# A change to a kernel

A Trainium2 kernel in raw Bass. Each change is traced through the code before it is run; then its result is given, and at the end why.

## The inputs

From the reference program:

~~~python
D_MODEL = 1024
BATCH = 1
SEQ = 256
DEPTH = 2
DEC_BATCH = 8
DEC_SEQ = 8
PAST_LEN = 256
PAGE_SIZE = 128
MIX_WIDTH = D_MODEL
N_MIXERS = 4
GROUP_WIDTH = MIX_WIDTH // N_MIXERS
HEAD_DIM = 64
ATT_HEADS = GROUP_WIDTH // HEAD_DIM
MOBA_BLOCK = 256
MOBA_TOP_K = 3
QUERY_BLOCK = 128
POOL_WINDOWS = (2, 4, 8, 16)
POOL_GROUP = GROUP_WIDTH // len(POOL_WINDOWS)
POOL_HIST = max(POOL_WINDOWS) - 1
CONV_WIDTH = 31
CONV_HIST = CONV_WIDTH - 1
GMLP_CHUNK = 128
GMLP_HEADS = 4
GMLP_HEAD_DIM = GROUP_WIDTH // GMLP_HEADS
IN_COLS = 3 * GROUP_WIDTH + GROUP_WIDTH + 2 * GROUP_WIDTH + 2 * GROUP_WIDTH
FFN_DIM = ((8 * D_MODEL // 3 + 127) // 128) * 128
RMS_EPS = 1e-6
LN_EPS = 1e-5
kernel_name = 'hymba_moba_pool_conv_gmlp_step'
~~~

The reference program's inputs, by name, type and shape:

~~~text
x_prompt: float32 [1, 256, 1024]
x_sample: float32 [8, 8, 1024]
cache_k: float32 [2, 20, 128, 4, 64]
cache_v: float32 [2, 20, 128, 4, 64]
state_pool: float32 [2, 8, 15, 256]
state_conv: float32 [2, 8, 30, 256]
page_table: int32 [8, 2]
ffn1_norm: float32 [2, 1024]
ffn1_w_gate: float32 [2, 1024, 2816]
ffn1_w_up: float32 [2, 1024, 2816]
ffn1_w_down: float32 [2, 2816, 1024]
mix_norm: float32 [2, 1024]
w_in: float32 [2, 1024, 2048]
q_norm: float32 [2, 64]
k_norm: float32 [2, 64]
pool_w: float32 [2, 4, 64, 64]
pool_scale: float32 [2, 256]
conv_w: float32 [2, 31, 256]
conv_b: float32 [2, 256]
conv_ln_g: float32 [2, 256]
conv_ln_b: float32 [2, 256]
conv_pw: float32 [2, 256, 256]
gate_norm: float32 [2, 256]
spatial_w: float32 [2, 4, 128, 128]
spatial_b: float32 [2, 4, 128]
w_out: float32 [2, 1024, 1024]
ffn2_norm: float32 [2, 1024]
ffn2_w_gate: float32 [2, 1024, 2816]
ffn2_w_up: float32 [2, 1024, 2816]
ffn2_w_down: float32 [2, 2816, 1024]
~~~

## The kernel

This version passes the check below. Parts that the changes do not touch are left out, as marked.

~~~python
from contextlib import ExitStack
import concourse.bass as bass
from concourse import mybir
F32 = mybir.dt.float32
F32R = mybir.dt.float32r
I32 = mybir.dt.int32
ALU = mybir.AluOpType
ACT = mybir.ActivationFunctionType
AX = mybir.AxisListType
P = 128
DEPTH, D_MODEL, FFN = 2, 1024, 2816
SEQ, DEC_B, DEC_T = 256, 8, 8
NS = DEC_B * DEC_T
TOK = SEQ + NS
PAST, PAGE = 256, 128
PAGES = PAST // PAGE
HEADS, HEAD = 4, 64
KEYS = PAST + DEC_T
POOL_HIST, CONV_W, CONV_HIST = 15, 31, 30
RMS_EPS, LN_EPS = 1e-6, 1e-5
SCALE = HEAD ** -0.5
DT = D_MODEL // P
FT = FFN // P
GT = 2
IT_G, IT_D, IT_I, IT_O = FT // 2, DT, 4, 2
BASE_G1 = 0
BASE_D1 = BASE_G1 + IT_G
BASE_I = BASE_D1 + IT_D
BASE_O = BASE_I + IT_I
BASE_G2 = BASE_O + IT_O
BASE_D2 = BASE_G2 + IT_G
ITS = BASE_D2 + IT_D
# ... lines 33 to 39 left out
T_I = T_D1 + DT
T_O = T_I + 16
T_G2 = T_O + DT
T_D2 = T_G2 + 4 * IT_G
TILES = T_D2 + DT
V_QG, V_KG, V_PS, V_CB, V_LG, V_LB, V_GG, V_CW = 0, 1, 2, 4, 6, 8, 10, 12
NV = V_CW + CONV_W * GT
CONSTS = (("ones", P), ("ident", P), ("dist", 3 * P), ("alibi", KEYS), ("newm", 2 * NS), ("bmask", NS),
          ("e8", NS), ("gsel", GT * P), ("tril", P), ("hsum", 4 * 8), ("hrep", 4 * P),
          ("first", GT * (POOL_HIST + 1)), ("window", GT))
NC_ = sum(n for _, n in CONSTS)
SMALLS = 8
STATES = 11
class Signal:
    def __init__(self, sem, per_layer, head=0):
        self.sem, self.per, self.head = sem, per_layer, head
    def at(self, layer, k):
        return layer * self.per + (k + self.head)
def hybrid_decoder(nc, xT, w8, w11, gains, vecs, consts, pool_w, conv_pw, sp_wT, sp_b,
# ... lines 59 to 61 left out
    with ctx:
# ... lines 63 to 94 left out
        vec = sb("vec", [P, DEPTH * NV])
# ... lines 96 to 102 left out
        conv_in = sb("conv_in", [P, GT, CONV_HIST + SEQ + DEC_B * (CONV_HIST + DEC_T)])
        pool_in = sb("pool_in", [P, GT, POOL_HIST + SEQ + DEC_B * (POOL_HIST + DEC_T)])
        conv_y = sb("conv_y", [P, GT, TOK])
# ... lines 106 to 112 left out
        prob = sb("prob", [P, HEADS, 3 * P])
# ... lines 114 to 116 left out
        qk = sb("qk", [P, 4, TOK], at=ffn_region)
# ... lines 118 to 138 left out
        qk_root = tmp[0:8, 2, :]
# ... lines 140 to 144 left out
        at, views = 0, {}
# ... lines 146 to 149 left out
        bank = [ctx.enter_context(nc.psum_tensor(f"bank{i}", [P, 512], F32)) for i in range(8)]
        def sig(name, per_layer, head=0):
            return Signal(ctx.enter_context(nc.semaphore(name)), per_layer, head)
# ... lines 153 to 180 left out
        glu_ok = sig("glu_ok", 4)
        taps = sig("taps", 2 * CONV_W)
        batch_taps = sig("batch_taps", 2 * (CONV_HIST - DEC_T + 1))
        late_taps = sig("late_taps", 2 * DEC_T)
        qk_sq = sig("qk_sq", 4)
        qk_sum = sig("qk_sum", 1)
        qk_rt = sig("qk_rt", 1)
        qk_inv = sig("qk_inv", 1)
        qk_rep = sig("qk_rep", 4)
        qk_ok = sig("qk_ok", 4)
        pads = sig("pads", 6)
        sp_ok = sig("sp_ok", 4)
        sp_rep = sig("sp_rep", 1)
        v_tr = sig("v_tr", 2)
        v_copied = sig("v_copied", 2)
        p_scores = sig("p_scores", 4)
        p_biased = sig("p_biased", 4)
        p_max = sig("p_max", 3)
        p_exp = sig("p_exp", 8)
        p_norm = sig("p_norm", 3)
        p_tr = sig("p_tr", 4)
        p_copied = sig("p_copied", 4)
        p_att = sig("p_att", 2)
        p_att_hi = sig("p_att_hi", 2)
        s_scores = sig("s_scores", 2)
        s_biased = sig("s_biased", 2)
        s_max = sig("s_max", 2)
        s_exp = sig("s_exp", 2)
        s_norm = sig("s_norm", 3)
        s_tr = sig("s_tr", 2)
        s_copied = sig("s_copied", 4)
        s_out = sig("s_out", 2)
# ... lines 213 to 224 left out
        gm_ok = sig("gm_ok", 2)
        gm_hi = sig("gm_hi", 2)
        pool_step = sig("pool_step", 12)
        pool_mm = sig("pool_mm", 2)
        pool_hi = sig("pool_hi", 2)
        cv_mean = sig("cv_mean", 1)
        cv_cent = sig("cv_cent", 2)
        cv_sq = sig("cv_sq", 2)
        cv_var = sig("cv_var", 1)
        cv_rt = sig("cv_rt", 1)
        cv_ln = sig("cv_ln", 3)
        cv_act = sig("cv_act", 2)
        cv_pw = sig("cv_pw", 2)
        cv_hi = sig("cv_hi", 2)
        mix_ok = sig("mix_ok", 9)
        P_TR_BANK = (4, 5, 6, 0)
        MIX_ORDER = ((6, 3), (7, 4), (2, 5), (3, 6), (4, 7), (5, 8), (0, 9), (1, 9))
        def split_tokens(ap2d, width, hist):
            prompt = ap2d[:, 0:hist + SEQ]
            rows = ap2d[:, hist + SEQ:hist + SEQ + DEC_B * width].rearrange("p (b t) -> p b t", b=DEC_B)
            return prompt, rows
        def batch(ap2d):
            return ap2d.rearrange("p (b t) -> p b t", b=DEC_B)
        def hold(engine, sem, value):
            engine.wait_ge(sem, value)
            engine.sem_inc(passed.sem, 1)
        block = ctx.enter_context(nc.Block())
        @block.sync
        def _(sp):
            sp.dma_start(gain[:, :], gains).then_inc(gain_in.sem, 16)
            for n in range(2):
                half = slice(n * DT // 2, (n + 1) * DT // 2)
                sp.dma_start(x[:, half, :], xT[:, half, :]).then_inc(x_in[n].sem, 16)
            def load_slot(L, base, i, j, weights, row, halves):
                sp.wait_ge(split.sem, L * split.per + (base + i) * 4 + j + 1)
                first, count = halves[j]
                src = weights[bass.ds(row, 1), j % 2, :, first * P:(first + count) * P].rearrange("a p n -> (a p) n")
                sp.dma_start(raw[:, j, 0:count * P], src).then_inc(raw_in[j].sem, 16)
            def load(L, base, i, weights, row, halves):
                for j in range(4):
                    load_slot(L, base, i, j, weights, row, halves)
# ... lines 266 to 278 left out
            def load_past(L, b):
                one = bass.ds(L, 1)
                for n in range(PAGES):
                    page = sp.value_load(page_row[0:1, bass.ds(b * PAGES + n, 1)],
                                         min_val=0, max_val=cache_v.shape[1] - 1)
                    at_page = bass.ds(page, 1)
                    sp.dma_start(k_all[:, :, bass.ds(b, 1), n * PAGE:(n + 1) * PAGE].rearrange("p c b t -> p c (b t)"),
                                 cache_kT[one, at_page, :, :, :].rearrange("l a p c t -> (l a p) c t")).then_inc(kv_in.sem, 16)
                    sp.dma_start(v_past[:, bass.ds(b * PAGES + n, 1), :].rearrange("p b t -> p (b t)"),
                                 cache_v[one, at_page, :, :].rearrange("l a p n -> (l a p) n")).then_inc(kv_in.sem, 16)
            def store_states(L):
                layer = bass.ds(L, 1)
                sp.wait_ge(mix_ok.sem, mix_ok.at(L, mix_ok.per))
                sp.dma_start(kT[layer, :, :, :].rearrange("l c p t -> p (l c) t"), qk[:, 1:4:2, :]).then_inc(states_out.sem, 16)
                sp.dma_start(vT[layer, :, :, :].rearrange("l c p t -> p (l c) t"), z_v[:, :, :]).then_inc(states_out.sem, 16)
                sp.dma_start(poolT[layer, :, :, :].rearrange("l c p t -> p (l c) t"), pool_in[:, :, SEQ:SEQ + POOL_HIST]).then_inc(states_out.sem, 16)
                sp.dma_start(convT[layer, :, :, :].rearrange("l c p t -> p (l c) t"), conv_in[:, :, SEQ:SEQ + CONV_HIST]).then_inc(states_out.sem, 16)
                sp.dma_start(gateT[layer, :, :, :].rearrange("l c p t -> p (l c) t"), z_w[:, :, SEQ:TOK]).then_inc(states_out.sem, 16)
                for c in range(GT):
# ... lines 298 to 333 left out
        def _(pool):
            pool.sem_inc(split.sem, 4)
            def split_iteration(L, base, i, halves):
                for j in range(4):
                    count = halves[j][1]
                    pool.wait_ge(split_hi.sem, L * split_hi.per + (base + i) * 4 + j + 1)
                    pool.tensor_tensor(w_lo[:, j, 0:count * P], raw[:, j, 0:count * P],
                                       w_hi[:, j, 0:count * P].bitcast(F32), ALU.subtract).then_inc(split.sem, 1)
            def late_history_taps(L):
                pool.wait_ge(qk_ok.sem, qk_ok.at(L, 4))
                pool.wait_ge(glu_ok.sem, glu_ok.at(L, 4))
                hold(pool, batch_taps.sem, batch_taps.at(L, batch_taps.per))
# ... lines 346 to 348 left out
                for n in range(DEC_T):
# ... lines 350 to 355 left out
                    pool.wait_ge(late_taps.sem, late_taps.at(L, 2 * n + 1))
                    pool.tensor_tensor(sums, sums, products, ALU.add).then_inc(late_taps.sem, 1)
            def window_sums(L):
                width = POOL_HIST + SEQ + DEC_B * (POOL_HIST + DEC_T)
                pool.wait_ge(taken.sem, taken.at(L, T_I + 11))
                pool.wait_ge(small_in.sem, small_in.at(L, 16 * SMALLS))
                steps = [0]
                def done(ins):
                    ins.then_inc(pool_step.sem, 1)
                    steps[0] += 1
                    hold(pool, pool_step.sem, pool_step.at(L, steps[0]))
                def add(dst, src, lanes, c, shift, lead):
                    done(pool.tensor_tensor(dst[lanes, c, lead:width], src[lanes, c, lead:width],
                                            src[lanes, c, lead - shift:width - shift], ALU.add))
# ... lines 370 to 416 left out
        def _(pe):
            pe.sem_inc(slots.sem, 4)
            def use_slot(L, base, i, j, out, k_tiles, in_hi, in_lo, first, last, before_k=None):
                pe.wait_ge(split.sem, L * split.per + (base + i) * 4 + (j + 1 + split.head))
                for n, k in enumerate(k_tiles):
                    if before_k:
                        before_k(n, k)
                    hi, lo = w_hi[:, j, n * P:(n + 1) * P], w_lo[:, j, n * P:(n + 1) * P]
                    pe.matmul(out, hi, in_hi[:, k, :], start=first and n == 0, stop=False)
                    pe.matmul(out, hi, in_lo[:, k, :], start=False, stop=False)
                    end = n == len(k_tiles) - 1
                    mm = pe.matmul(out, lo, in_hi[:, k, :], start=False, stop=last and end)
                mm.then_inc(slots.sem, 1)
            def bank_free(L, tile):
                pe.wait_ge(taken.sem, L * taken.per + tile + 1)
            def sum_squares(L, n):
                pe.wait_ge(consts_in.sem, 48)
                pe.wait_ge(summed.sem, L * summed.per + (n + 1) * (DT + 1))
                pe.matmul(bank[6][:, 0:TOK], views["ones"], sumsq[:, :], start=True, stop=True).then_inc(norm_sum.sem, 1)
            def column(L, base, tile0, norm, i, j, first=False):
                bank_free(L, i * 4 + (tile0 + j))
                ready = (lambda n, k: pe.wait_ge(xg_lo_ok.sem, L * xg_lo_ok.per + norm * DT + k + 1)) if first and j == 0 else None
                use_slot(L, base, i, j, bank[j][:, 0:TOK], range(8), xg_hi, xg_lo, True, True, ready)
                if first and j == 0:
                    sum_squares(L, norm)
            def columns(L, base, tile0, norm, i, first=False):
                for j in range(4):
                    column(L, base, tile0, norm, i, j, first)
            def down(L, base, tile0, ffn):
                with pe.Fori(0, IT_D // 2) as i2:
                    for e in range(2):
                        i = i2 * 2 + e
                        pe.wait_ge(taken.sem, L * taken.per + i + (tile0 - 2 + 1 + 4))
                        for j, ks in enumerate((range(0, 6), range(11, 17), range(6, 11), range(17, 22))):
                            pe.wait_ge(h_lo_ok.sem, h_lo_ok.at(L, ffn * FT + ks[-1] + 1))
                            use_slot(L, base, i, j, bank[4 + e][:, 0:TOK], ks, h_hi, h_lo, j == 0, j == 3)
            def gate_up(L, base, tile0, norm):
                columns(L, base, tile0, norm, 0, first=True)
                with pe.Fori(1, IT_G) as i:
                    columns(L, base, tile0, norm, i)
            def qk_sums(L):
                pe.wait_ge(qk_sq.sem, qk_sq.at(L, 4))
                hsum = views["hsum"].rearrange("p (t n) -> p t n", t=4)
                for t in range(4):
                    mm = pe.matmul(bank[4][0:8, 0:TOK], hsum[:, t, :], qk_square[:, t, :], start=t == 0, stop=t == 3)
                mm.then_inc(qk_sum.sem, 1)
            def qk_spread(L):
                pe.wait_ge(qk_inv.sem, qk_inv.at(L, 1))
                hrep = views["hrep"].rearrange("p (t n) -> p t n", t=4)
                for t in range(4):
                    pe.matmul(bank[4 + t][:, 0:TOK], hrep[0:8, t, :], qk_root, start=True, stop=True).then_inc(qk_rep.sem, 1)
            def prompt_scores(L):
                pe.wait_ge(qk_ok.sem, qk_ok.at(L, 4))
                for h in range(HEADS):
                    c, lanes = h // 2, slice(64 * (h % 2), 64 * (h % 2) + 64)
                    for t in range(2):
                        mm = pe.matmul(bank[4 + h][:, t * P:t * P + (t + 1) * P], qk[lanes, 2 * c, t * P:(t + 1) * P],
                                       qk[lanes, 2 * c + 1, 0:(t + 1) * P], start=True, stop=True)
                    mm.then_inc(p_scores.sem, 1)
            def value_rows(L):
                pe.wait_ge(taken.sem, taken.at(L, T_O))
                for c in range(GT):
                    for t in range(2):
                        mm = pe.transpose(bank[3][:, t * 2 * P + c * P:t * 2 * P + (c + 1) * P], z_v[:, c, t * P:(t + 1) * P], ident)
                mm.then_inc(v_tr.sem, 1)
                pe.wait_ge(sp_ok.sem, sp_ok.at(L, 3))
                pe.matmul(bank[1][0:NS, 256:288].rearrange("p (g t) -> p g t", g=HEADS), views["e8"][0:8, :],
                          w_sp[0:8, :, 0:DEC_T], start=True, stop=True).then_inc(sp_rep.sem, 1)
                for c in range(GT):
                    mm = pe.transpose(bank[1][0:NS, c * P:(c + 1) * P], z_v[:, c, SEQ:TOK], ident)
                mm.then_inc(v_tr.sem, 1)
            def batch_scores(L):
                pe.wait_ge(pads.sem, pads.at(L, 6))
                pe.wait_ge(kv_in.sem, kv_in.at(L, kv_in.per))
                for g in range(2):
                    pe.wait_ge(p_biased.sem, p_biased.at(L, g + 1))
                    for b4 in range(4):
                        b = 4 * g + b4
                        for c in range(GT):
                            mm = pe.matmul(bank[4 + g][32 * b4:32 * b4 + 32, 0:KEYS], q_pad[:, c, b, :], k_all[:, c, b, :],
                                           start=c == 0, stop=c == 1)
                    mm.then_inc(s_scores.sem, 1)
            def gate_square_sum(L):
                pe.wait_ge(gm_sq_ok.sem, gm_sq_ok.at(L, 2))
                pe.wait_ge(p_biased.sem, p_biased.at(L, 3))
                for c in range(GT):
                    mm = pe.matmul(bank[6][:, 0:TOK], views["ones"], gm_sq[:, c, :], start=c == 0, stop=c == 1)
                mm.then_inc(gm_sum.sem, 1)
            def conv_mean(L):
                pe.wait_ge(taps.sem, taps.at(L, taps.per))
                pe.wait_ge(late_taps.sem, late_taps.at(L, late_taps.per))
                pe.wait_ge(p_biased.sem, p_biased.at(L, 4))
                for c in range(GT):
                    mm = pe.matmul(bank[7][:, 0:TOK], views["ones"], conv_y[:, c, :], start=c == 0, stop=c == 1)
                mm.then_inc(cv_mean.sem, 1)
            def conv_variance(L):
                pe.wait_ge(cv_sq.sem, cv_sq.at(L, 2))
                for c in range(GT):
                    mm = pe.matmul(bank[7][:, 0:TOK], views["ones"], conv_sq[:, c, :], start=c == 0, stop=c == 1)
                mm.then_inc(cv_var.sem, 1)
            def prompt_attention_transposes(L):
                pe.wait_ge(p_norm.sem, p_norm.at(L, 3))
                pe.wait_ge(s_biased.sem, s_biased.at(L, 2))
                pe.wait_ge(gm_rt.sem, gm_rt.at(L, 1))
                for h in range(HEADS):
                    for n in range(3):
                        mm = pe.transpose(bank[P_TR_BANK[h]][:, n * P:(n + 1) * P], prob[:, h, n * P:(n + 1) * P], ident)
                    mm.then_inc(p_tr.sem, 1)
            def gate_value_rows(L):
                pe.wait_ge(p_copied.sem, p_copied.at(L, 3))
                pe.wait_ge(gm_v.sem, gm_v.at(L, 3))
                for c in range(GT):
                    for t in range(2):
                        mm = pe.transpose(bank[2][:, t * 2 * P + c * P:t * 2 * P + (c + 1) * P], z_w[:, c, t * P:(t + 1) * P], ident)
                mm.then_inc(gm_tr.sem, 1)
                for c in range(GT):
                    mm = pe.transpose(bank[6][0:NS, c * P:(c + 1) * P], z_w[:, c, SEQ:TOK], ident)
                mm.then_inc(gm_tr.sem, 1)
            def prompt_attention(L):
                pe.wait_ge(p_copied.sem, p_copied.at(L, 4))
                pe.wait_ge(v_copied.sem, v_copied.at(L, 1))
                for c in range(GT):
                    for h2 in range(2):
                        h, lanes = 2 * c + h2, slice(64 * h2, 64 * h2 + 64)
                        for t in range(2):
                            for kt in range(t + 1):
                                mm = pe.matmul(bank[4 + c][lanes, t * P:(t + 1) * P], v_tok[:, kt, h * 64:(h + 1) * 64],
                                               prob_t[:, h, (t + kt) * P:(t + kt + 1) * P], start=kt == 0, stop=kt == t)
                    mm.then_inc(p_att.sem, 1)
# ... lines 546 to 561 left out
            def batch_probabilities(L):
                pe.wait_ge(s_norm.sem, s_norm.at(L, 3))
                pe.wait_ge(gm_copied.sem, gm_copied.at(L, 2))
                pe.wait_ge(cv_rt.sem, cv_rt.at(L, 1))
                for g in range(2):
                    for n in range(PAGES):
                        pe.transpose(bank[6 + g][:, n * P:(n + 1) * P], prob_s[:, g, n * P:(n + 1) * P], ident)
                    pe.transpose(bank[6 + g][0:NS, PAST:PAST + P], prob_new[:, g, :, :].rearrange("p b t -> p (b t)"),
                                 ident).then_inc(s_tr.sem, 1)
            def batch_attention(L):
                for g in range(2):
                    pe.wait_ge(s_copied.sem, s_copied.at(L, 2 * g + 2))
                    pe.matmul(bank[2 + g][:, 0:GT * P], prob_nt[:, g, :], v_tok_s[:, :], start=True, stop=False, skip_group_check=True)
                    for b4 in range(4):
                        for n in range(PAGES):
                            mm = pe.matmul(bank[2 + g][32 * b4:32 * b4 + 32, 0:GT * P],
                                           prob_st[:, g, n * P + 32 * b4:n * P + 32 * b4 + 32],
                                           v_past[:, (4 * g + b4) * PAGES + n, :], start=False,
                                           stop=b4 == 3 and n == PAGES - 1, skip_group_check=True)
                    mm.then_inc(s_out.sem, 1)
            def batch_attention_transposes(L):
                pe.wait_ge(s_out_ok.sem, s_out_ok.at(L, 2))
                for c in range(GT):
                    for g in range(2):
                        mm = pe.transpose(bank[6][:, (2 * c + g) * P:(2 * c + g + 1) * P], out_s[:, g, c * P:(c + 1) * P], ident)
                mm.then_inc(s_out_tr.sem, 1)
            def pool_map(L):
                pe.wait_ge(s_out_ok.sem, s_out_ok.at(L, 2))
                pe.wait_ge(pool_step.sem, pool_step.at(L, pool_step.per))
                for c in range(GT):
                    pe.matmul(bank[(7, 3)[c]][:, 0:TOK], w_pool[:, c, :], pool_m[:, c, :], start=True, stop=True).then_inc(pool_mm.sem, 1)
            def conv_map(L):
                pe.wait_ge(mix_ok.sem, mix_ok.at(L, 2))
                pe.wait_ge(cv_act.sem, cv_act.at(L, 2))
                for m in range(GT):
                    for c in range(GT):
                        mm = pe.matmul(bank[4 + m][:, 0:TOK], w_pw[:, c, m * P:(m + 1) * P], conv_y[:, c, :], start=c == 0, stop=c == 1)
                    mm.then_inc(cv_pw.sem, 1)
            with pe.Fori(0, DEPTH) as L:
# ... lines 601 to 630 left out
                with pe.Fori(0, IT_O) as i:
                    for j in range(4):
                        bank_free(L, i * 4 + (T_O + j))
                        counts = dict(MIX_ORDER)
                        ready = (lambda n, k: pe.wait_ge(mix_ok.sem, mix_ok.at(L, counts[k]))) if j == 0 else None
                        use_slot(L, BASE_O, i, j, bank[j][:, 0:TOK], [k for k, _ in MIX_ORDER], mix_hi, mix_lo, True, True, ready)
                gate_up(L, BASE_G2, T_G2, 2)
                down(L, BASE_D2, T_D2, 1)
        @block.scalar
        def _(act):
            act.sem_inc(states_out.sem, 16)
            def root_of_norm(L, n):
                act.wait_ge(norm_sum.sem, norm_sum.at(L, n + 1))
                act.activation(root[:, :], bank[6][:, 0:TOK], ACT.Sqrt, bias=eps_rms, scale=1.0 / D_MODEL).then_inc(norm_root.sem, 1)
            def round_input(gain_col, d):
                act.activation(xg_hi[:, bass.ds(d, 1), :].rearrange("p a t -> p (a t)"), x[:, bass.ds(d, 1), :].rearrange("p a t -> p (a t)"),
                               ACT.Identity, scale=gain[:, bass.ds(gain_col, 1)]).then_inc(xg_hi_ok.sem, 1)
            def norm_input(gain_col, d, e, sum_count):
                round_input(gain_col, d)
                hold(act, summed.sem, sum_count)
                act.activation(square[:, e, :], x[:, bass.ds(d, 1), :].rearrange("p a t -> p (a t)"), ACT.Square).then_inc(squared.sem, 1)
            def round_slot(L, base, i, j, halves):
                count = halves[j][1]
                act.wait_ge(raw_in[j].sem, L * raw_in[j].per + (base + i) * 16 + 16)
                act.wait_ge(slots.sem, L * slots.per + (base + i) * 4 + j + 1)
                act.activation(w_hi[:, j, 0:count * P], raw[:, j, 0:count * P], ACT.Copy).then_inc(split_hi.sem, 1)
            def silu(L, i, m, tile0):
                act.wait_ge(taken.sem, L * taken.per + i * 4 + (tile0 + 2 * m + 1 + taken.head))
                act.activation(tmp[:, 2 + m, :], tmp[:, m, :], ACT.Silu).then_inc(silu_ok.sem, 1)
            def round_h(L, i, m, ffn):
                hold(act, h_ok.sem, L * h_ok.per + i * 2 + (ffn * FT + m + 1))
                act.activation(h_hi[:, bass.ds(i * 2 + m, 1), :].rearrange("p a t -> p (a t)"), tmp[:, 6 + m, :],
                               ACT.Copy).then_inc(h_hi_ok.sem, 1)
            def gate_up(L, base, tile0, ffn):
                def step(i, base_next, i_next, halves):
                    for m in range(2):
                        round_slot(L, base_next, i_next, 2 * m, halves)
                        silu(L, i, m, tile0)
                        round_slot(L, base_next, i_next, 2 * m + 1, halves)
                        round_h(L, i, m, ffn)
                act.preload_act_table(ACT.Silu)
                with act.Fori(0, IT_G - 1) as i:
                    step(i, base, i + 1, HALVES8)
                step(IT_G - 1, base + IT_G, 0, HALVES11)
            def norm_tile(L, tile0, norm, d, e):
                hold(act, taken.sem, L * taken.per + d + (tile0 + 1 + taken.head))
                norm_input(L * (3 * DT) + d + norm * DT, d, e, L * summed.per + d + norm * (DT + 1))
            def down(L, base, tile0, norm, last):
                def step(i, e):
                    for j in range(4):
                        round_slot(L, base, i + 1, j, HALVES11)
                    norm_tile(L, tile0, norm, i, e)
# ... lines 683 to 706 left out
            with act.Fori(0, DEPTH) as L:
# ... lines 708 to 711 left out
                def sigmoid(c):
                    act.wait_ge(taken.sem, taken.at(L, T_I + 2 * c + 2))
                    act.activation(z_g[:, c, :], z_g[:, c, :], ACT.Sigmoid).then_inc(glu_sig.sem, 1)
# ... lines 715 to 726 left out
                act.wait_ge(qk_sum.sem, qk_sum.at(L, 1))
                act.activation(qk_root, bank[4][0:8, 0:TOK], ACT.Sqrt, bias=eps_rms[0:8, :], scale=1.0 / HEAD).then_inc(qk_rt.sem, 1)
                round_slot(L, BASE_I, 3, 2, HALVES8)
                round_slot(L, BASE_I, 3, 3, HALVES8)
                def gelu(z, tile):
                    act.wait_ge(taken.sem, taken.at(L, tile + 1))
                    act.activation(z, z, ACT.Gelu_apprx_tanh).then_inc(gelu_ok.sem, 1)
# ... lines 734 to 741 left out
                for t in range(2):
                    for h in range(HEADS):
                        cols = slice(t * P, t * P + (t + 1) * P)
                        act.activation(prob[:, h, cols], prob[:, h, cols], ACT.Exp, bias=stat[:, 8 + 4 * t + h:9 + 4 * t + h],
                                       scale=SCALE, accum_out=stat[:, 16 + 4 * t + h:17 + 4 * t + h]).then_inc(p_exp.sem, 1)
                round_slot(L, BASE_O, 0, 1, HALVES8)
                act.wait_ge(s_max.sem, s_max.at(L, 2))
# ... lines 749 to 754 left out
                for c in range(GT):
                    act.wait_ge(cv_cent.sem, cv_cent.at(L, c + 1))
                    act.activation(conv_sq[:, c, :], conv_y[:, c, :], ACT.Square).then_inc(cv_sq.sem, 1)
                for h in range(HEADS):
                    act.wait_ge(p_tr.sem, p_tr.at(L, h + 1))
# ... lines 760 to 779 left out
                for c in range(GT):
                    hold(act, cv_ln.sem, cv_ln.at(L, c + 2))
                    act.activation(conv_y[:, c, :], conv_y[:, c, :], ACT.Silu, scale=vec[:, bass.ds(L * NV + (V_LG + c), 1)],
                                   bias=vec[:, bass.ds(L * NV + (V_LB + c), 1)]).then_inc(cv_act.sem, 1)
                for c in range(GT):
                    act.wait_ge(gm_ok.sem, gm_ok.at(L, c + 1))
# ... lines 786 to 789 left out
                for c in range(GT):
                    hold(act, pool_mm.sem, pool_mm.at(L, c + 1))
                    act.activation(mix_hi[:, 2 + c, :], bank[(7, 3)[c]][:, 0:TOK], ACT.Identity,
                                   scale=vec[:, bass.ds(L * NV + (V_PS + c), 1)]).then_inc(pool_hi.sem, 1)
                for c in range(GT):
                    act.wait_ge(cv_pw.sem, cv_pw.at(L, c + 1))
# ... lines 796 to 808 left out
        def _(dve):
# ... lines 810 to 818 left out
            def input_rest(gain_col, d, tile_count):
                one = x[:, bass.ds(d, 1), :].rearrange("p a t -> p (a t)")
                dve.wait_ge(xg_hi_ok.sem, tile_count + 1)
                dve.scalar_tensor_tensor(out=xg_lo[:, bass.ds(d, 1), :].rearrange("p a t -> p (a t)"), in0=one,
                                         scalar=gain[:, bass.ds(gain_col, 1)],
                                         in1=xg_hi[:, bass.ds(d, 1), :].bitcast(F32).rearrange("p a t -> p (a t)"),
                                         op0=ALU.mult, op1=ALU.subtract).then_inc(xg_lo_ok.sem, 1)
            def add_square(squares, signal, tile_count, sum_count):
                dve.wait_ge(signal.sem, tile_count + 1)
                dve.wait_ge(summed.sem, sum_count + 1)
                dve.tensor_tensor(sumsq[:, :], sumsq[:, :], squares, ALU.add).then_inc(summed.sem, 1)
            def invert_norm(L, n):
                dve.wait_ge(norm_root.sem, norm_root.at(L, n + 1))
                dve.reciprocal(rms[:, :], root[:, :]).then_inc(norm_ok.sem, 1)
                dve.memset(sumsq[:, :], 0.0).then_inc(summed.sem, 1)
                hold(dve, norm_ok.sem, norm_ok.at(L, n + 1))
            def gate_up_step(L, base, tile0, ffn, i):
                for m in range(2):
                    f = L * (2 * FT) + i * 2 + (ffn * FT + m + 1)
                    tiles = L * TILES + i * 4 + (tile0 + 2 * m + taken.head)
                    done = L * slots.per + i * 4 + (4 * base + 2 * m + slots.head)
                    dve.wait_ge(slots.sem, done + 1)
                    dve.tensor_tensor(tmp[:, m, :], bank[2 * m][:, 0:TOK], rms[:, :], ALU.mult).then_inc(taken.sem, 1)
                    dve.wait_ge(slots.sem, done + 2)
                    dve.tensor_tensor(tmp[:, 4 + m, :], bank[2 * m + 1][:, 0:TOK], rms[:, :], ALU.mult).then_inc(taken.sem, 1)
                    dve.wait_ge(silu_ok.sem, f)
# ... lines 845 to 850 left out
            def gate_up(L, base, tile0, ffn):
                with dve.Fori(0, IT_G) as i:
                    gate_up_step(L, base, tile0, ffn, i)
            def residual(L, base, tile0, norm, factor, tiles_an_iteration, banks):
                n_banks = len(banks)
                with dve.Fori(0, DT // n_banks) as i:
                    for e in range(n_banks):
                        d = i * n_banks + e
                        slots_a_tile = 4 // tiles_an_iteration
                        dve.wait_ge(slots.sem, L * slots.per + d * slots_a_tile + (4 * base + slots_a_tile + slots.head))
                        one = x[:, bass.ds(d, 1), :].rearrange("p a t -> p (a t)")
                        dve.scalar_tensor_tensor(out=one, in0=bank[banks[e]][:, 0:TOK], scalar=factor, in1=one,
                                                 op0=ALU.mult, op1=ALU.add).then_inc(taken.sem, 1)
                        input_rest(L * (3 * DT) + d + norm * DT, d, L * (3 * DT) + d + norm * DT)
                        add_square(square[:, e % 2, :], squared, L * (3 * DT) + d + (norm - 1) * DT, L * summed.per + d + norm * (DT + 1))
            for d in range(DT):
                input_rest(d, d, d)
            for d in range(DT // 2):
                dve.tensor_tensor(tmp[:, d, :], x[:, d, :], x[:, d, :], ALU.mult).then_inc(squared_first.sem, 1)
            for d in range(DT):
                signal, first = (squared_first, 0) if d < DT // 2 else (squared_too, DT // 2)
                add_square(tmp[:, d, :], signal, d - first, d)
            def take(L, t, dst, b=None):
                dve.wait_ge(slots.sem, slots.at(L, 4 * BASE_I + t + 1))
                dve.tensor_tensor(dst, bank[t % 4][:, 0:TOK], rms[:, :], ALU.mult).then_inc(taken.sem, 1)
            def history(c):
                return split_tokens(conv_in[:, c, :], CONV_HIST + DEC_T, CONV_HIST)[1]
            def prompt_tap(L, k, c):
                dve.wait_ge(taps.sem, L * taps.per + k * GT + (c - 1))
                dve.scalar_tensor_tensor(out=conv_y[:, c, 0:SEQ], in0=conv_in[:, c, bass.ds(k, SEQ)],
                                         scalar=vec[:, bass.ds(L * NV + k * GT + (V_CW + c), 1)],
                                         in1=conv_y[:, c, 0:SEQ], op0=ALU.mult, op1=ALU.add).then_inc(taps.sem, 1)
            def prompt_taps(L, k0, k1):
                if k0 == 0:
                    for c in range(GT):
                        dve.wait_ge(glu_ok.sem, glu_ok.at(L, 2 * c + 1))
                        dve.tensor_scalar(conv_y[:, c, 0:SEQ], conv_in[:, c, 0:SEQ], vec[:, bass.ds(L * NV + (V_CW + c), 1)],
                                          vec[:, bass.ds(L * NV + (V_CB + c), 1)], ALU.mult, ALU.add).then_inc(taps.sem, 1)
                    k0 = 1
                assert (k1 - k0) % 5 == 0
                with dve.Fori(0, (k1 - k0) // 5) as i:
                    for u in range(5):
                        for c in range(GT):
                            prompt_tap(L, i * 5 + (k0 + u), c)
            def history_tap(L, k, c):
                y = batch(conv_y[:, c, SEQ:TOK])
                weight = vec[:, bass.ds(L * NV + k * GT + (V_CW + c), 1)]
                window = history(c)[:, :, bass.ds(k, DEC_T)]
                if isinstance(k, int) and k == 0:
                    dve.tensor_scalar(y, window, weight, vec[:, bass.ds(L * NV + (V_CB + c), 1)], ALU.mult, ALU.add).then_inc(batch_taps.sem, 1)
                else:
                    dve.wait_ge(batch_taps.sem, L * batch_taps.per + k * GT + (c - 1))
                    dve.scalar_tensor_tensor(out=y, in0=window, scalar=weight, in1=y, op0=ALU.mult, op1=ALU.add).then_inc(batch_taps.sem, 1)
            def gate_up_and_history(L, base, tile0, ffn):
                gate_up_step(L, base, tile0, ffn, 0)
# ... lines 906 to 916 left out
            with dve.Fori(0, DEPTH) as L:
# ... lines 918 to 921 left out
                dve.tensor_copy(bias_sp[:, 0:SEQ].rearrange("p (n t) -> p n t", n=2),
                                b_sp[:, :].rearrange("p (n t) -> p n t", n=1).to_broadcast([HEADS, 2, P])).then_inc(sp_ok.sem, 1)
                dve.tensor_copy(batch(bias_sp[:, SEQ:TOK]),
                                b_sp[:, 0:DEC_T].rearrange("p (n t) -> p n t", n=1).to_broadcast([HEADS, DEC_B, DEC_T])).then_inc(sp_ok.sem, 1)
                residual(L, BASE_D1, T_D1, 1, 0.5, 1, (4, 5))
                invert_norm(L, 1)
# ... lines 928 to 930 left out
                for c in range(GT):
                    dve.wait_ge(glu_sig.sem, glu_sig.at(L, c + 1))
                    dve.tensor_tensor(conv_in[:, c, CONV_HIST:CONV_HIST + SEQ], z_a[:, c, 0:SEQ], z_g[:, c, 0:SEQ], ALU.mult).then_inc(glu_ok.sem, 1)
                    dve.tensor_tensor(history(c)[:, :, CONV_HIST:], batch(z_a[:, c, SEQ:TOK]), batch(z_g[:, c, SEQ:TOK]), ALU.mult).then_inc(glu_ok.sem, 1)
                def take_pool(c):
                    dve.wait_ge(slots.sem, slots.at(L, 4 * BASE_I + 8 + 2 * c + 1))
                    dve.tensor_tensor(pool_in[:, c, POOL_HIST:POOL_HIST + SEQ], bank[2 * c][:, 0:SEQ], rms[:, 0:SEQ], ALU.mult)
                    _, rows = split_tokens(pool_in[:, c, :], POOL_HIST + DEC_T, POOL_HIST)
                    dve.tensor_tensor(rows[:, :, POOL_HIST:], batch(bank[2 * c][:, SEQ:TOK]), batch(rms[:, SEQ:TOK]), ALU.mult).then_inc(taken.sem, 1)
                prompt_taps(L, 0, 11)
                take(L, 4, qk[:, 0, :])
                take(L, 5, qk[:, 1, :])
                take(L, 6, qk[:, 2, :])
                prompt_taps(L, 11, 16)
                take(L, 7, qk[:, 3, :])
                prompt_taps(L, 16, 21)
                take_pool(0)
                take(L, 9, z_w[:, 0, :])
                dve.wait_ge(qk_rt.sem, qk_rt.at(L, 1))
                dve.reciprocal(qk_root, qk_root).then_inc(qk_inv.sem, 1)
                take_pool(1)
                take(L, 11, z_w[:, 1, :])
                for t in range(4):
                    dve.wait_ge(qk_rep.sem, qk_rep.at(L, t + 1))
                    dve.scalar_tensor_tensor(out=qk[:, t, :], in0=qk[:, t, :], scalar=vec[:, bass.ds(L * NV + (V_QG, V_KG)[t % 2], 1)],
                                             in1=bank[4 + t][:, 0:TOK], op0=ALU.mult, op1=ALU.mult).then_inc(qk_ok.sem, 1)
                dve.wait_ge(qk_ok.sem, qk_ok.at(L, 4))
                for c in range(GT):
                    for h2 in range(2):
                        lanes, h = slice(64 * h2, 64 * h2 + 64), 2 * c + h2
                        dve.tensor_copy(q_pad[lanes, c, :, h * DEC_T:(h + 1) * DEC_T], batch(qk[lanes, 2 * c, SEQ:TOK])).then_inc(pads.sem, 1)
                    dve.tensor_copy(k_all[:, c, :, PAST:KEYS], batch(qk[:, 2 * c + 1, SEQ:TOK])).then_inc(pads.sem, 1)
                prompt_taps(L, 21, 26)
                take(L, 12, z_u[:, 0, :])
                for h in range(HEADS):
                    dve.wait_ge(p_scores.sem, p_scores.at(L, h + 1))
                    dve.scalar_tensor_tensor(out=prob[:, h, :], in0=views["dist"], scalar=2.0 ** (-8.0 * (h + 1) / HEADS) / SCALE,
                                             in1=bank[4 + h][:, 0:3 * P], op0=ALU.mult, op1=ALU.add).then_inc(p_biased.sem, 1)
                dve.wait_ge(p_biased.sem, p_biased.at(L, 4))
                dve.tensor_reduce(stat[:, 0:4], prob[:, :, 0:P], AX.X, ALU.max).then_inc(p_max.sem, 1)
                dve.tensor_reduce(stat[:, 4:8], prob[:, :, P:3 * P], AX.X, ALU.max).then_inc(p_max.sem, 1)
                dve.wait_ge(p_max.sem, p_max.at(L, 2))
                dve.tensor_scalar(stat[:, 8:16], stat[:, 0:8], -SCALE, None, ALU.mult).then_inc(p_max.sem, 1)
                take(L, 13, z_v[:, 0, :])
                for k in range(26, CONV_W):
                    for c in range(GT):
                        prompt_tap(L, k, c)
                for g in range(2):
                    dve.wait_ge(s_scores.sem, s_scores.at(L, g + 1))
                    dve.tensor_tensor(prob_s[:, g, :], bank[4 + g][:, 0:KEYS], views["alibi"], ALU.add).then_inc(s_biased.sem, 1)
                dve.wait_ge(s_biased.sem, s_biased.at(L, 2))
                dve.tensor_reduce(stat[:, 32:34], prob_s[:, :, :], AX.X, ALU.max).then_inc(s_max.sem, 1)
                dve.wait_ge(s_max.sem, s_max.at(L, 1))
                dve.tensor_scalar(stat[:, 34:36], stat[:, 32:34], -SCALE, None, ALU.mult).then_inc(s_max.sem, 1)
                dve.wait_ge(p_exp.sem, p_exp.at(L, 8))
                dve.reciprocal(stat[:, 24:32], stat[:, 16:24]).then_inc(p_norm.sem, 1)
                dve.wait_ge(p_norm.sem, p_norm.at(L, 1))
                for t in range(2):
                    cols, n = slice(t * P, t * P + (t + 1) * P), (t + 1) * P
                    inv = stat[:, 24 + 4 * t:28 + 4 * t].rearrange("p (h n) -> p h n", n=1).to_broadcast([P, HEADS, n])
                    dve.tensor_tensor(prob[:, :, cols], prob[:, :, cols], inv, ALU.mult).then_inc(p_norm.sem, 1)
                take(L, 14, z_u[:, 1, :])
                dve.wait_ge(cv_mean.sem, cv_mean.at(L, 1))
                for c in range(GT):
                    dve.scalar_tensor_tensor(out=conv_y[:, c, :], in0=bank[7][:, 0:TOK], scalar=-1.0 / (GT * P), in1=conv_y[:, c, :],
                                             op0=ALU.mult, op1=ALU.add).then_inc(cv_cent.sem, 1)
                dve.wait_ge(gm_rt.sem, gm_rt.at(L, 1))
                dve.reciprocal(gm_root[:, :], gm_root[:, :]).then_inc(gm_v.sem, 1)
# ... lines 999 to 1009 left out
                dve.tensor_tensor(prob_new[:, :, :, :],
                                  prob_s[:, :, PAST:KEYS].rearrange("p g (b t) -> p g b t", b=1).to_broadcast([P, 2, DEC_B, DEC_T]),
                                  views["newm"].rearrange("p (g b t) -> p g b t", g=2, b=DEC_B), ALU.mult).then_inc(s_norm.sem, 1)
                dve.wait_ge(cv_rt.sem, cv_rt.at(L, 1))
                dve.reciprocal(conv_root[:, :], conv_root[:, :]).then_inc(cv_ln.sem, 1)
                dve.wait_ge(cv_ln.sem, cv_ln.at(L, 1))
                for c in range(GT):
                    dve.tensor_tensor(conv_y[:, c, :], conv_y[:, c, :], conv_root[:, :], ALU.mult).then_inc(cv_ln.sem, 1)
                dve.wait_ge(sp_rep.sem, sp_rep.at(L, 1))
                dve.wait_ge(v_copied.sem, v_copied.at(L, 2))
# ... lines 1020 to 1023 left out
                def low_part(c, out_lo, src, out_hi):
                    dve.tensor_tensor(out_lo, src, out_hi.bitcast(F32), ALU.subtract).then_inc(mix_ok.sem, 1)
# ... lines 1026 to 1044 left out
                for c in range(GT):
                    for h2 in range(2):
                        lanes, h = slice(64 * h2, 64 * h2 + 64), 2 * c + h2
                        src = bank[6][lanes, 2 * c * P:2 * (c + 1) * P].rearrange("p (b n) -> p b n", b=DEC_B)[:, :, h * DEC_T:(h + 1) * DEC_T]
                        dve.tensor_copy(batch(att_s[lanes, c, :]), src).then_inc(s_att.sem, 1)
                dve.wait_ge(s_att_hi.sem, s_att_hi.at(L, 1))
                low_part(0, mix_lo[:, 0:2, SEQ:TOK], att_s[:, :, :], mix_hi[:, 0:2, SEQ:TOK])
# ... lines 1052 to 1056 left out
def _constants(np):
    BIG = -1.0e30
# ... lines 1059 to 1088 left out
        lanes = slice(64 * (g % 2), 64 * (g % 2) + 64)
# ... lines 1090 to 1093 left out
def kernel(**inputs):
# ... lines 1095 to 1098 left out
    n_pool = a["cache_k"].shape[1]
    def cols(w):
        d, r, n = w.shape
        return w.reshape(d, r // P, P, n // P, P).transpose(0, 3, 2, 1, 4)
    def halves(first, second):
        both = np.stack([first, second], 2)
        d, it, ab, half = both.shape[:4]
        return both.transpose(0, 1, 2, 4, 3, 5, 6).reshape(d, it, ab, P, -1)
    def gate_up(g, u):
        g, u = cols(g), cols(u)
        pair = lambda w: w.reshape(DEPTH, FT // 2, 2, P, DT, P)
        return halves(pair(g), pair(u))
    def down(w):
        w = cols(w)
        return np.stack([w[:, :, :, :11], w[:, :, :, 11:]], 2).reshape(DEPTH, DT, 2, P, 11 * P)
# ... lines 1114 to 1130 left out
        lanes = slice(64 * (g % 2), 64 * (g % 2) + 64)
# ... lines 1132 to 1156 left out
    for name, v in arrays.items():
        v = np.ascontiguousarray(v)
        feed[f"in_{name}"] = v
        args.append(nc.dram_tensor(f"in_{name}", v.shape, mybir.dt.from_np(v.dtype), kind="ExternalInput").ap())
    for name, shape in outs.items():
        args.append(nc.dram_tensor(f"out_{name}", shape, F32, kind="ExternalOutput").ap())
# ... lines 1163 to 1167 left out
    def rows(t):
        return np.ascontiguousarray(t.transpose(0, 3, 1, 2)).reshape(DEPTH, -1, width)
    def state(t):
        return np.ascontiguousarray(t.transpose(0, 3, 4, 1, 2)).reshape(DEPTH, DEC_B, -1, width)
# ... lines 1172 to 1180 left out
~~~

## The check

Each version is built for the chip and then run in the instruction-level simulator with its race detector on. The run must end, and the outputs must be finite and agree with the reference within bounds. A version can fail by a data race, a semaphore race, a deadlock, NaN or inf, wrong values, a read of memory that it has not written, or a refusal by the build. The simulator fills memory that was never written with NaN and refuses most reads of bytes that still belong to an earlier tile.

## Change 1, to the kernel above

~~~diff
--- before.py
+++ after.py
@@ -193,8 +193,8 @@
         sp_rep = sig("sp_rep", 1)
         v_tr = sig("v_tr", 2)
         v_copied = sig("v_copied", 2)
-        p_scores = sig("p_scores", 4)
-        p_biased = sig("p_biased", 4)
+        p_scores = sig("p_scores", 2 * HEADS)
+        p_biased = sig("p_biased", 2 * HEADS)
         p_max = sig("p_max", 3)
         p_exp = sig("p_exp", 8)
         p_norm = sig("p_norm", 3)
@@ -237,6 +237,10 @@
         cv_pw = sig("cv_pw", 2)
         cv_hi = sig("cv_hi", 2)
         mix_ok = sig("mix_ok", 9)
+        conv_sum = bank[7][:, :].rearrange("p (c t) -> p c t", c=GT)
+        score = lambda t, h: bank[4][:, h * P:(h + 1) * P] if t == 0 else bank[5 + h % 2][:, h // 2 * 2 * P:(h // 2 + 1) * 2 * P]
+        SCORE_ORDER = ((0, 0), (0, 2), (1, 1), (1, 3), (0, 1), (0, 3), (1, 0), (1, 2))
+        QK_BANK = (4, 5, 6, 4)
         P_TR_BANK = (4, 5, 6, 0)
         MIX_ORDER = ((6, 3), (7, 4), (2, 5), (3, 6), (4, 7), (5, 8), (0, 9), (1, 9))
         def split_tokens(ap2d, width, hist):
@@ -464,15 +468,17 @@
                 pe.wait_ge(qk_inv.sem, qk_inv.at(L, 1))
                 hrep = views["hrep"].rearrange("p (t n) -> p t n", t=4)
                 for t in range(4):
-                    pe.matmul(bank[4 + t][:, 0:TOK], hrep[0:8, t, :], qk_root, start=True, stop=True).then_inc(qk_rep.sem, 1)
+                    if t == 3:
+                        pe.wait_ge(qk_ok.sem, qk_ok.at(L, 1))
+                    pe.matmul(bank[QK_BANK[t]][:, 0:TOK], hrep[0:8, t, :], qk_root, start=True, stop=True).then_inc(qk_rep.sem, 1)
             def prompt_scores(L):
                 pe.wait_ge(qk_ok.sem, qk_ok.at(L, 4))
-                for h in range(HEADS):
+                for n, (t, h) in enumerate(SCORE_ORDER):
                     c, lanes = h // 2, slice(64 * (h % 2), 64 * (h % 2) + 64)
-                    for t in range(2):
-                        mm = pe.matmul(bank[4 + h][:, t * P:t * P + (t + 1) * P], qk[lanes, 2 * c, t * P:(t + 1) * P],
-                                       qk[lanes, 2 * c + 1, 0:(t + 1) * P], start=True, stop=True)
-                    mm.then_inc(p_scores.sem, 1)
+                    if n == 4:
+                        pe.wait_ge(p_scores.sem, p_scores.at(L, 2))
+                    pe.matmul(score(t, h), qk[lanes, 2 * c, t * P:(t + 1) * P], qk[lanes, 2 * c + 1, 0:(t + 1) * P],
+                              start=True, stop=True).then_inc(p_scores.sem, 1)
             def value_rows(L):
                 pe.wait_ge(taken.sem, taken.at(L, T_O))
                 for c in range(GT):
@@ -489,7 +495,7 @@
                 pe.wait_ge(pads.sem, pads.at(L, 6))
                 pe.wait_ge(kv_in.sem, kv_in.at(L, kv_in.per))
                 for g in range(2):
-                    pe.wait_ge(p_biased.sem, p_biased.at(L, g + 1))
+                    pe.wait_ge(p_biased.sem, p_biased.at(L, 6 + 2 * g))
                     for b4 in range(4):
                         b = 4 * g + b4
                         for c in range(GT):
@@ -498,14 +504,13 @@
                     mm.then_inc(s_scores.sem, 1)
             def gate_square_sum(L):
                 pe.wait_ge(gm_sq_ok.sem, gm_sq_ok.at(L, 2))
-                pe.wait_ge(p_biased.sem, p_biased.at(L, 3))
+                pe.wait_ge(p_biased.sem, p_biased.at(L, 8))
                 for c in range(GT):
                     mm = pe.matmul(bank[6][:, 0:TOK], views["ones"], gm_sq[:, c, :], start=c == 0, stop=c == 1)
                 mm.then_inc(gm_sum.sem, 1)
             def conv_mean(L):
                 pe.wait_ge(taps.sem, taps.at(L, taps.per))
                 pe.wait_ge(late_taps.sem, late_taps.at(L, late_taps.per))
-                pe.wait_ge(p_biased.sem, p_biased.at(L, 4))
                 for c in range(GT):
                     mm = pe.matmul(bank[7][:, 0:TOK], views["ones"], conv_y[:, c, :], start=c == 0, stop=c == 1)
                 mm.then_inc(cv_mean.sem, 1)
@@ -877,14 +882,15 @@
                 return split_tokens(conv_in[:, c, :], CONV_HIST + DEC_T, CONV_HIST)[1]
             def prompt_tap(L, k, c):
                 dve.wait_ge(taps.sem, L * taps.per + k * GT + (c - 1))
-                dve.scalar_tensor_tensor(out=conv_y[:, c, 0:SEQ], in0=conv_in[:, c, bass.ds(k, SEQ)],
+                out = conv_y[:, c, 0:SEQ] if isinstance(k, int) and k == CONV_W - 1 else conv_sum[:, c, :]
+                dve.scalar_tensor_tensor(out=out, in0=conv_in[:, c, bass.ds(k, SEQ)],
                                          scalar=vec[:, bass.ds(L * NV + k * GT + (V_CW + c), 1)],
-                                         in1=conv_y[:, c, 0:SEQ], op0=ALU.mult, op1=ALU.add).then_inc(taps.sem, 1)
+                                         in1=conv_sum[:, c, :], op0=ALU.mult, op1=ALU.add).then_inc(taps.sem, 1)
             def prompt_taps(L, k0, k1):
                 if k0 == 0:
                     for c in range(GT):
                         dve.wait_ge(glu_ok.sem, glu_ok.at(L, 2 * c + 1))
-                        dve.tensor_scalar(conv_y[:, c, 0:SEQ], conv_in[:, c, 0:SEQ], vec[:, bass.ds(L * NV + (V_CW + c), 1)],
+                        dve.tensor_scalar(conv_sum[:, c, :], conv_in[:, c, 0:SEQ], vec[:, bass.ds(L * NV + (V_CW + c), 1)],
                                           vec[:, bass.ds(L * NV + (V_CB + c), 1)], ALU.mult, ALU.add).then_inc(taps.sem, 1)
                     k0 = 1
                 assert (k1 - k0) % 5 == 0
@@ -953,7 +959,7 @@
                 for t in range(4):
                     dve.wait_ge(qk_rep.sem, qk_rep.at(L, t + 1))
                     dve.scalar_tensor_tensor(out=qk[:, t, :], in0=qk[:, t, :], scalar=vec[:, bass.ds(L * NV + (V_QG, V_KG)[t % 2], 1)],
-                                             in1=bank[4 + t][:, 0:TOK], op0=ALU.mult, op1=ALU.mult).then_inc(qk_ok.sem, 1)
+                                             in1=bank[QK_BANK[t]][:, 0:TOK], op0=ALU.mult, op1=ALU.mult).then_inc(qk_ok.sem, 1)
                 dve.wait_ge(qk_ok.sem, qk_ok.at(L, 4))
                 for c in range(GT):
                     for h2 in range(2):
@@ -962,11 +968,12 @@
                     dve.tensor_copy(k_all[:, c, :, PAST:KEYS], batch(qk[:, 2 * c + 1, SEQ:TOK])).then_inc(pads.sem, 1)
                 prompt_taps(L, 21, 26)
                 take(L, 12, z_u[:, 0, :])
-                for h in range(HEADS):
-                    dve.wait_ge(p_scores.sem, p_scores.at(L, h + 1))
-                    dve.scalar_tensor_tensor(out=prob[:, h, :], in0=views["dist"], scalar=2.0 ** (-8.0 * (h + 1) / HEADS) / SCALE,
-                                             in1=bank[4 + h][:, 0:3 * P], op0=ALU.mult, op1=ALU.add).then_inc(p_biased.sem, 1)
-                dve.wait_ge(p_biased.sem, p_biased.at(L, 4))
+                for t, h, done in ((1, 1, 4), (1, 3, 4), (0, 0, 6), (0, 1, 6), (0, 2, 6), (0, 3, 6), (1, 0, 8), (1, 2, 8)):
+                    cols = slice(t * P, t * P + (t + 1) * P)
+                    dve.wait_ge(p_scores.sem, p_scores.at(L, done))
+                    dve.scalar_tensor_tensor(out=prob[:, h, cols], in0=views["dist"][:, cols], scalar=2.0 ** (-8.0 * (h + 1) / HEADS) / SCALE,
+                                             in1=score(t, h), op0=ALU.mult, op1=ALU.add).then_inc(p_biased.sem, 1)
+                dve.wait_ge(p_biased.sem, p_biased.at(L, 8))
                 dve.tensor_reduce(stat[:, 0:4], prob[:, :, 0:P], AX.X, ALU.max).then_inc(p_max.sem, 1)
                 dve.tensor_reduce(stat[:, 4:8], prob[:, :, P:3 * P], AX.X, ALU.max).then_inc(p_max.sem, 1)
                 dve.wait_ge(p_max.sem, p_max.at(L, 2))
~~~

### Trace

1. The hunks in order.
 - `p_scores` and `p_biased` go from 4 to `2 * HEADS` = 8 increments a layer.
 - New names: `conv_sum` (bank 7 as [P, 2, 256]), `score(t, h)` (banks 4, 5, 6), `SCORE_ORDER`, `QK_BANK = (4, 5, 6, 4)`.
 - `qk_spread`: t = 3 goes to bank 4 instead of 7, after a wait on `qk_ok` 1.
 - `prompt_scores`: eight matmuls with one increment each, and a wait on `p_scores` 2 at n = 4.
 - `batch_scores`: `p_biased` 1, 2 become 6, 8.
 - `gate_square_sum`: `p_biased` 3 becomes 8. `conv_mean`: the wait on `p_biased` 4 is removed.
 - `prompt_tap` and `prompt_taps`: the running sum moves from `conv_y[:, c, 0:SEQ]` to `conv_sum`; tap 30 writes `conv_y`.
 - VectorE normalisation reads `bank[QK_BANK[t]]`; the bias loop has eight instructions over `prob[:, h, cols]`.

2. `score` by hand. For t = 0: bank 4, columns 0:128, 128:256, 256:384, 384:512 for h = 0..3. For t = 1: h = 0 is bank 5, 0:256; h = 2 is bank 5, 256:512; h = 1 is bank 6, 0:256; h = 3 is bank 6, 256:512. No overlap, and each output is inside one 2 KiB bank. The matmul's N is `(t + 1) * P` = 128 or 256, equal to the slice width.

3. Row tiles. `lanes` is 0:64 for even h and 64:128 for odd h, so two row tiles are used. Can both write one bank at once? The Trainium skill (PSUM) states that two TensorE writes from different row tiles into one bank and quadrant collide. Issue order: n = 0 (0,0) bank 4 low rows; n = 1 (0,2) bank 4 low; n = 2 (1,1) bank 6 high; n = 3 (1,3) bank 6 high; n = 4 (0,1) bank 4 high; n = 5 (0,3) bank 4 high; n = 6 (1,0) bank 5 low; n = 7 (1,2) bank 5 low. Only bank 4 mixes tiles. Before n = 4 stands `pe.wait_ge(p_scores.sem, p_scores.at(L, 2))`, and the increments sit on the matmuls, so n = 0 and 1 have completed. Banks 5 and 6 each see one tile only.

4. Does `start=True` on a neighbour in bank 4 damage earlier scores? It clears written-bits, not data, and every one of these matmuls is a whole group with `stop=True`. No partial sum is open.

5. `qk_spread`. t = 0 writes bank 4 after `qk_inv`, which follows the ScalarE read of bank 4 through `qk_rt`. t = 3 overwrites bank 4; its new wait on `qk_ok` 1 is met by VectorE's t = 0 multiply, which is the reader of bank 4. VectorE's t = 3 waits for `qk_rep` 4, so it reads the new contents. Only VectorE increments `qk_ok`, in queue order.

6. Can that new wait hang? VectorE reaches its first `qk_ok` after `take_pool(1)` and `take(L, 11, ...)`, and the latter needs `slots.at(L, 4 * BASE_I + 12)`. TensorE must therefore have issued column tiles 10 and 11 before `qk_spread`, t = 3. Formerly `qk_spread` needed only `qk_inv`, which comes after take 9. The sequence of calls on TensorE is left out (lines 601 to 630), so this cannot be settled. The printed ScalarE order puts the square root before `round_slot(L, BASE_I, 3, 2, ...)`, and the VectorE order puts the consumption after take 11, which suits a spread after tile 11 but does not prove it. This stays a residual risk.

7. `prompt_scores` against earlier readers: `qk_ok` 4 covers VectorE's reads of banks 4, 5, 6 and 4. So the writes of n = 0 to n = 7 find all three banks drained. The operands `qk[:, 0..3]` are complete by the same wait.

8. Bias loop. (1,1) and (1,3) wait for `p_scores` 4: n = 0..3 are finished, so bank 6 is complete. TensorE may then still write banks 4 and 5, which are other banks. (0,0)..(0,3) wait for 6: n = 4, 5 are done, bank 4 complete. (1,0), (1,2) wait for 8: bank 5 complete. No read shares a bank with a running write. `prob` columns: t = 0 is 0:128, t = 1 is 128:384, and `views["dist"][:, cols]` uses the same columns; the old layout was also t = 0 at 0:128 and t = 1 at 128:384 over the same `dist`. The slope depends on h only. All 4 x 384 columns are written before `tensor_reduce`, which waits for `p_biased` 8. Each instruction has one PSUM input and one SBUF input.

9. `p_biased` counts: 1, 2 are bank 6; 3..6 are bank 4; 7, 8 are bank 5. `batch_scores` g = 0 writes bank 4 after 6; g = 1 writes bank 5 after 8. `gate_square_sum` writes bank 6 after 8, although 2 would free it. Does the higher count close a cycle? VectorE between counts 3 and 8 waits only on `p_scores`, which `prompt_scores` supplies without waiting on `p_biased`. The old count 3 already needed score 3, so `prompt_scores` precedes it on TensorE. No cycle appears.

10. Layer arithmetic: `at(1, 8)` = 16 with per = 8, and eight increments a layer on both signals agree. Every printed use of the two was converted or removed; the reads in the left-out lines, if any, are not visible.

11. Convolution sums. k = 0 writes `conv_sum[:, c, :]` (fp32, 256 columns, legal for VectorE into PSUM). Tap k = 1, c = 0 waits taps 1*2 - 1 = 1, the first write; k = 1, c = 1 waits 2. Middle, k = 15, c = 0: 29 = 2*14 + 1, which includes k = 14, c = 0. Last, k = 30, c = 1: 60, which includes k = 29, c = 1 (the 60th). Only `range(26, CONV_W)` can give the plain integer 30; the loop bodies reach 25. So exactly k = 30 writes `conv_y[:, c, 0:SEQ]`, for both c. Operands: `conv_in` in SBUF, `conv_sum` in PSUM, one PSUM input, shapes [P, 256].

12. Who else touches bank 7 while the sum lives there? Printed users on TensorE: `conv_mean`, `conv_variance`, `batch_probabilities` (bank 6 + 1) and `pool_map`. Columns use banks 0..3, `down` banks 4 and 5, `value_rows` 3 and 1, `batch_scores` 4 and 5. The old tenants, spread t = 3 and head 3's scores, have moved. `conv_mean` waits `taps.at(L, 62)`, so the last read of `conv_sum` and the write of `conv_y` are complete; the later users follow the mean through `cv_cent` and `cv_rt`. The removed `p_biased` 4 guarded only head 3's scores in bank 7, so nothing is lost.

13. Second layer: k = 0 writes bank 7 again after ScalarE's pool read of bank 7. That read bears `pool_hi`, and `MIX_ORDER` has the out projection wait on `mix_ok`, whose increments come from VectorE. The VectorE wait on `pool_hi` is in a left-out line; VectorE also passes `BASE_O`, gate/up and down of the layer's end before returning, which depend on all mixer tiles. So the reuse is far downstream.

14. `conv_y[:, c, SEQ:TOK]` keeps its own writers, `batch_taps` and `late_taps`; `conv_mean` waits for `late_taps`. Nobody in the printed lines reads the prompt part before tap 30. The values are the same fp32 operations in the same order.

15. Weighing. Bank layout, row tiles, counts and reuse close on printed lines. The riskiest new access is n = 4, the high row tile writing bank 4, closed by the `p_scores` 2 wait. The one open point is step 6, a possible hang if `qk_spread` stood ahead of tiles 10 and 11. The forecast is a pass, with deadlock as the chief alternative.

Verdict before the run: it passes the check (chance of passing: 77 in 100).

### Result

The version passed the check.

## Why change 1 passed

A near version failed with a data race:

~~~text
PsumBankConflict: PSUM bank conflict (core 0): DVE READ(bank4) and the earlier PE WRITE(bank4) both use PSUM bank 4, partitions 0-31, and nothing orders them: the earlier instruction is PE instruction #1908 and engine DVE is only synchronized with PE instructions through #1907.
Prior Instruction I-2285 :  PE Matmult out=[dt.float32@bank4_set+256:[[512, 128], [1, 128]]] in=[dt.float32@qk_83_set+960:[[1280, 64], [1, 128]], dt.float32@qk_83_set+640:[[1280, 64], [1, 128]]] start_tensor_calc=True stop_tensor_calc=True tile_size=(64, 128) tile_position=(0, 0)  update:S[p_scores]++1
[cut]
~~~

From that version to this one:

~~~diff
--- before.py
+++ after.py
@@ -969,7 +969,7 @@
                 prompt_taps(L, 21, 26)
                 take(L, 12, z_u[:, 0, :])
-                for n, (t, h) in enumerate(SCORE_ORDER):
+                for t, h, done in ((1, 1, 4), (1, 3, 4), (0, 0, 6), (0, 1, 6), (0, 2, 6), (0, 3, 6), (1, 0, 8), (1, 2, 8)):
                     cols = slice(t * P, t * P + (t + 1) * P)
-                    dve.wait_ge(p_scores.sem, p_scores.at(L, n + 1))
+                    dve.wait_ge(p_scores.sem, p_scores.at(L, done))
                     dve.scalar_tensor_tensor(out=prob[:, h, cols], in0=views["dist"][:, cols], scalar=2.0 ** (-8.0 * (h + 1) / HEADS) / SCALE,
                                              in1=score(t, h), op0=ALU.mult, op1=ALU.add).then_inc(p_biased.sem, 1)
~~~

The change puts the scores of several heads into one PSUM bank, so the riskiest place is VectorE reading one head's scores while TensorE still writes another's. The deciding rule comes from the Trainium skill (PSUM) and the message alike: two engines must be ordered by bank and quadrant, even on disjoint columns.

In `SCORE_ORDER` bank 4 gets its last write at the sixth matmul, bank 6 at the fourth and bank 5 at the eighth. The passing loop waits `p_scores.at(L, done)` with `done` 6, 4 and 8 for exactly those banks, so no score read meets a running score write in its bank.

The near version waited `n + 1`. Its first read, `score(0, 0)` in bank 4, waited for 1, which covers only the first matmul. The message names a bank 4 write at element 256, tile position (0, 0), which is `score(0, 2)`, the second matmul; VectorE was synchronised only through the instruction before it (#1907 against #1908). The reading instruction is cut from the message, so `score(0, 0)` is the likely reader.

In the kernel before the change each head had its own bank, `bank[4 + h]`, and one increment after both its matmuls, so `h + 1` was enough. The wait on `p_scores` 2 before the fifth matmul separates row tiles in bank 4; its removal was not run.

On a chip. No chip run of this version is shown, and a pass in the simulator leaves that open.

The trace in hindsight. Step 8 decided it: it matched `done` 4, 6 and 8 with the last writes of banks 6, 4 and 5, and found that "No read shares a bank with a running write." Step 15 named a different riskiest access, the row tiles at n = 4, which step 3 had closed soundly. Step 6 rested on the left-out TensorE sequence, lines 601 to 630; the pass settles its doubt about a hang in the simulator. Steps 10 and 13 also leaned on left-out lines, for other uses of the two signals and for the VectorE wait on `pool_hi`.

To carry over. When scores that had a bank each are packed several to a bank, check that every reader on another engine waits for the last write into that bank, not only for the write of its own columns, or that the later writes wait for its read.
